# A change to a kernel

A Trainium2 kernel in Tile for eight cores. Each change is traced through the code before it is run; then its result is given, and at the end why.

## The reference

~~~python
import jax, jax.numpy as jnp
from jax import lax
import numpy as np
D_MODEL = 2048
BATCH = 1
SEQ = 512
DEPTH = 1
CHUNK = 64
WINDOW = 128
WINDOW_CHUNKS = WINDOW // CHUNK
ROPE_THETA = 10000.0
EPS = 1e-6
Q_BLOCK = 128
MASK_VALUE = -1e30
A_HEADS = 16
A_KV_HEADS = 2
A_HEAD_DIM = 64
A_WIDTH = A_HEADS * A_HEAD_DIM
B_HEADS = 8
B_Q_LORA = 512
B_KV_LORA = 256
B_NOPE = 128
B_ROPE = 64
B_V = 128
B_WIDTH = B_HEADS * B_V
MIX_WIDTH = A_WIDTH + B_WIDTH
A_Q_COLS = A_WIDTH
A_K_COLS = A_KV_HEADS * A_HEAD_DIM
A_V_COLS = A_KV_HEADS * A_HEAD_DIM
A_G_COLS = A_WIDTH
B_CQ_COLS = B_Q_LORA
B_CKV_COLS = B_KV_LORA
B_KR_COLS = B_ROPE
B_G_COLS = B_WIDTH
IN_COLS = A_Q_COLS + A_K_COLS + A_V_COLS + A_G_COLS + B_CQ_COLS + B_CKV_COLS + B_KR_COLS + B_G_COLS
kernel_name = "hybrid_swa_sink_mla_gated_block"
def rms_norm(x, w):
    xf = x.astype(jnp.float32)
    y = xf * lax.rsqrt(jnp.mean(xf * xf, axis=-1, keepdims=True) + EPS)
    return (y * w.astype(jnp.float32)).astype(x.dtype)
def rope_tables(positions, dim):
    inv_freq = 1.0 / (ROPE_THETA ** (jnp.arange(0, dim, 2, dtype=jnp.float32) / dim))
    ang = positions.astype(jnp.float32)[:, None] * inv_freq[None, :]
    return jnp.cos(ang), jnp.sin(ang)
def apply_rope(t, cos, sin):
    half = t.shape[-1] // 2
    t1, t2 = t[..., :half], t[..., half:]
    c = cos[None, :, None, :].astype(t.dtype)
    s = sin[None, :, None, :].astype(t.dtype)
    return jnp.concatenate([t1 * c - t2 * s, t2 * c + t1 * s], axis=-1)
def split_columns(h):
    sizes = [A_Q_COLS, A_K_COLS, A_V_COLS, A_G_COLS, B_CQ_COLS, B_CKV_COLS, B_KR_COLS, B_G_COLS]
    offs = [int(o) for o in np.cumsum(sizes)[:-1]]
    return jnp.split(h, offs, axis=-1)
def swa_sink_attention(q, k, v, sinks):
    bsz, seq = q.shape[0], q.shape[1]
    n_chunks = seq // CHUNK
    groups = A_HEADS // A_KV_HEADS
    qc = q.reshape(bsz, n_chunks, CHUNK, A_KV_HEADS, groups, A_HEAD_DIM)
    def band(t):
        tc = t.reshape(bsz, n_chunks, CHUNK, A_KV_HEADS, A_HEAD_DIM)
        shifted = [jnp.pad(tc, ((0, 0), (j, 0), (0, 0), (0, 0), (0, 0)))[:, :n_chunks]
                   for j in range(WINDOW_CHUNKS - 1, -1, -1)]
        return jnp.concatenate(shifted, axis=2)
    kb, vb = band(k), band(v)
    scale = A_HEAD_DIM ** -0.5
    scores = jnp.einsum('bcqhgd,bckhd->bhgcqk', qc, kb).astype(jnp.float32) * scale
    chunk_idx = jnp.arange(n_chunks)[:, None]
    back = (WINDOW_CHUNKS - 1) - jnp.arange(WINDOW_CHUNKS * CHUNK)[None, :] // CHUNK
    valid = (chunk_idx - back) >= 0
    scores = jnp.where(valid[None, None, None, :, None, :], scores, MASK_VALUE)
    sink = jnp.broadcast_to(
        sinks.astype(jnp.float32).reshape(A_KV_HEADS, groups)[None, :, :, None, None, None],
        scores.shape[:-1] + (1,))
    probs = jax.nn.softmax(jnp.concatenate([scores, sink], axis=-1), axis=-1)[..., :-1]
    out = jnp.einsum('bhgcqk,bckhd->bcqhgd', probs.astype(v.dtype), vb)
    return out.reshape(bsz, seq, A_WIDTH)
def mla_attention(q_nope, q_rope, k_nope, k_rope, v):
    bsz, seq = q_nope.shape[0], q_nope.shape[1]
    n_blocks = seq // Q_BLOCK
    scale = (B_NOPE + B_ROPE) ** -0.5
    k_chunk = jnp.arange(seq) // CHUNK
    def to_blocks(t):
        return jnp.moveaxis(t.reshape((bsz, n_blocks, Q_BLOCK) + t.shape[2:]), 1, 0)
    def one_block(args):
        qn, qr, blk = args
        s = (jnp.einsum('bqhd,bkhd->bhqk', qn, k_nope)
             + jnp.einsum('bqhd,bkd->bhqk', qr, k_rope)).astype(jnp.float32) * scale
        q_chunk = (blk * Q_BLOCK + jnp.arange(Q_BLOCK)) // CHUNK
        allowed = k_chunk[None, :] <= q_chunk[:, None]
        s = jnp.where(allowed[None, None], s, MASK_VALUE)
        p = jax.nn.softmax(s, axis=-1)
        return jnp.einsum('bhqk,bkhd->bqhd', p.astype(v.dtype), v)
    out = lax.map(one_block, (to_blocks(q_nope), to_blocks(q_rope), jnp.arange(n_blocks)))
    out = jnp.moveaxis(out, 0, 1)
    return out.reshape(bsz, seq, B_WIDTH)
def setup_float32(seed: int = 0) -> dict:
    key = jax.random.key(0)
    ks = jax.random.split(key, 10)
    f32 = jnp.float32
    x = jax.random.normal(ks[0], (BATCH, SEQ, D_MODEL), f32)
    norm_in_w = 1.0 + 0.02 * jax.random.normal(ks[1], (D_MODEL,), f32)
    w_in = jax.random.normal(ks[2], (D_MODEL, IN_COLS), f32) * D_MODEL ** -0.5
    sinks_a = jax.random.normal(ks[3], (A_HEADS,), f32)
    q_a_norm_w = 1.0 + 0.02 * jax.random.normal(ks[4], (B_Q_LORA,), f32)
    w_q_b = jax.random.normal(ks[5], (B_Q_LORA, B_HEADS * (B_NOPE + B_ROPE)), f32) * B_Q_LORA ** -0.5
    kv_a_norm_w = 1.0 + 0.02 * jax.random.normal(ks[6], (B_KV_LORA,), f32)
    w_kv_b = jax.random.normal(ks[7], (B_KV_LORA, B_HEADS * (B_NOPE + B_V)), f32) * B_KV_LORA ** -0.5
    w_out = jax.random.normal(ks[8], (MIX_WIDTH, D_MODEL), f32) * MIX_WIDTH ** -0.5
    final_norm_w = 1.0 + 0.02 * jax.random.normal(ks[9], (D_MODEL,), f32)
    return {"x": x, "norm_in_w": norm_in_w, "w_in": w_in, "sinks_a": sinks_a,
            "q_a_norm_w": q_a_norm_w, "w_q_b": w_q_b, "kv_a_norm_w": kv_a_norm_w,
            "w_kv_b": w_kv_b, "w_out": w_out, "final_norm_w": final_norm_w}
def reference_float32(x, norm_in_w, w_in, sinks_a, q_a_norm_w, w_q_b, kv_a_norm_w, w_kv_b, w_out, final_norm_w):
    bsz, seq = x.shape[0], x.shape[1]
    positions = jnp.arange(seq, dtype=jnp.int32)
    cos_a, sin_a = rope_tables(positions, A_HEAD_DIM)
    cos_b, sin_b = rope_tables(positions, B_ROPE)
    for _ in range(DEPTH):
        h = rms_norm(x, norm_in_w)
        proj = jnp.einsum('bsd,dc->bsc', h, w_in)
        a_q, a_k, a_v, a_g, b_cq, b_ckv, b_kr, b_g = split_columns(proj)
        qa = apply_rope(a_q.reshape(bsz, seq, A_HEADS, A_HEAD_DIM), cos_a, sin_a)
        ka = apply_rope(a_k.reshape(bsz, seq, A_KV_HEADS, A_HEAD_DIM), cos_a, sin_a)
        va = a_v.reshape(bsz, seq, A_KV_HEADS, A_HEAD_DIM)
        out_a = swa_sink_attention(qa, ka, va, sinks_a) * jax.nn.silu(a_g)
        qb = jnp.einsum('bsr,rc->bsc', rms_norm(b_cq, q_a_norm_w), w_q_b)
        qb = qb.reshape(bsz, seq, B_HEADS, B_NOPE + B_ROPE)
        qb_nope = qb[..., :B_NOPE]
        qb_rope = apply_rope(qb[..., B_NOPE:], cos_b, sin_b)
        kvb = jnp.einsum('bsr,rc->bsc', rms_norm(b_ckv, kv_a_norm_w), w_kv_b)
        kvb = kvb.reshape(bsz, seq, B_HEADS, B_NOPE + B_V)
        kb_nope, vb = kvb[..., :B_NOPE], kvb[..., B_NOPE:]
        kb_rope = apply_rope(b_kr[:, :, None, :], cos_b, sin_b)[:, :, 0, :]
        out_b = mla_attention(qb_nope, qb_rope, kb_nope, kb_rope, vb) * jax.nn.silu(b_g)
        mixed = jnp.concatenate([out_a, out_b], axis=-1)
        x = x + jnp.einsum('bsc,cd->bsd', mixed, w_out)
    return rms_norm(x, final_norm_w)
_drawn_inputs = setup_float32
def setup_float32(seed=0):
    import zlib
    import numpy as np
    out = dict(_drawn_inputs(seed))
    spreads = {}
    factors = {'norm_in_w': 8.0,
     'sinks_a': 8.0,
     'q_a_norm_w': 8.0,
     'kv_a_norm_w': 8.0,
     'final_norm_w': 2.786}
    for name, (base, spread) in spreads.items():
        noise = np.random.default_rng([zlib.crc32(name.encode()), seed]).standard_normal(out[name].shape)
        drawn = base * np.exp(spread * noise) if base else spread * noise
        out[name] = __import__('jax').numpy.asarray(drawn.astype(out[name].dtype))
    for name, factor in factors.items():
        out[name] = (out[name] * factor).astype(out[name].dtype)
    return out
def setup_inputs():
    return {k: jnp.asarray(v).astype(jnp.bfloat16) for k, v in setup_float32(0).items()}
def reference(**inputs):
    out = reference_float32(**{k: v.astype(jnp.float32) for k, v in inputs.items()})
    return jax.tree.map(lambda v: v.astype(jnp.bfloat16), out)
~~~

## The kernel

This version passes the check below.

~~~python
import numpy as np
import concourse.bass as bass
from concourse import mybir
from concourse.libnrt import PhysicalAddress
from concourse.replica_groups import get_dma_mask_from_physical, logical_to_physical_core_id
F32 = mybir.dt.float32
F16 = mybir.dt.float16
BF16 = mybir.dt.bfloat16
ALU = mybir.AluOpType
ACTF = mybir.ActivationFunctionType
AX = mybir.AxisListType
GROUPS = [list(range(8))]
EPS = 1e-6
S = 512
P = 128
ALL8 = ("core_a", "core_b", "hbm")
G4 = ("core_b", "hbm")
TILE_OF = {(0, 0): 0, (1, 0): 1, (1, 1): 2, (0, 1): 3}
SCHEDULE = """
selects lat_mm0 mine_ev lat_send0 loads_a lat_sq0 lat_mm1 lat_send1 loads_b kr_mm lat_sq1
q_0 lsq_mm kr_rot lsq_send loads_c exp_table kr_rope loads_d
q_4 full_mm q_8 v_order full1 full0 rq q_12 rk_dg kr_order k_mm q_raw rqp kn_mm k_raw wqr_cp q_rot qn_mm q_sin
k_rope rk_mm qn_ev q_cos qr_mm q_bd rk_ev vb_mm qr_ev kn_ev A1S vb_ev g3_0 A1M qr_rot A0S va_mm qr_rope g2_0
A1X A0M B1S1 va_ev g2_4 A1N A0X B1S0 B1M1 A1T B1M0 g2_8 B1X1 A0N B1X0 B0S0 g2_12 B0M0 B1N1 B0S1 B0X0 A1E g3_4
g2_th B0M1 A1V g2_sil A0T B0X1 g3_8 B1N0 A0E A1G B1T0 B0N0 B1T1 B1E0 A0V B0N1 g3_12 B1E1 A0G B0T0 B0T1 g3_th
B1V0 B0E0 B1V1 B0E1 B0V0 g3_sil o2a sqrt_table B1G B0V1 o3a B0G o0a o3b o2b ys3 o0b ys2 o1a ys0 o1b yf3 ys1
yf2 yf0 yf1
"""
ON_VECTOR = ('A1E', 'B0E0', 'k_raw', 'q_raw', 'qr_ev')
def input_shard_spec():
    return {
        "w_q_b": (None, G4),
        "w_kv_b": (None, G4),
        "w_out": (None, ALL8),
        "sinks_a": (G4,),
        "final_norm_w": (ALL8,),
    }
def _tables():
    pos = np.arange(S, dtype=np.float32)
    inv = (1.0 / (np.float32(10000.0) ** (np.arange(0, 64, 2, dtype=np.float32) / np.float32(64)))).astype(np.float32)
    ang = pos[:, None] * inv[None, :]
    cos = np.concatenate([np.cos(ang).T] * 4, 0)
    sin = np.concatenate([np.sin(ang).T] * 4, 0)
    rot = np.zeros((P, P), np.float32)
    for m in range(P):
        if m % 64 < 32:
            rot[m + 32, m] = -1.0
        else:
            rot[m - 32, m] = 1.0
    eye = np.eye(P, dtype=np.float32)
    small = np.concatenate([eye, 0.5 * eye, rot], 1)
    full = np.concatenate([cos, sin], 1)[0:32]
    mask = []
    for hf in range(2):
        toks = np.concatenate([np.arange(P) + P * hf, np.arange(P) + P * (3 - hf)])
        m = np.zeros((8, 3 * P), np.float32)
        for j in range(2):
            for q in range(P):
                m[toks[P * j + q] // 64, P * j + q] = 1.0
        if hf == 0:
            m[0, 2 * P:] = 1.0
        mask.append(m)
    f = lambda a: np.ascontiguousarray(a).astype(np.float16)
    return f(small), f(full), f(np.concatenate(mask, 0))
def kernel(tc, ins, outs):
    with tc.sbuf_pool(name="sb", bufs=1) as sb, tc.psum_pool(name="ps", bufs=8) as pp, tc.manual_schedule():
        _body(tc, ins, outs, sb, pp)
def _body(tc, ins, outs, sb, pp):
    nc = tc.nc
    out = outs[0]
    x, w_in = ins["x"], ins["w_in"]
    names = ("small", "full", "mask")
    small_d, full_d, mask_d = [nc.inline_tensor(a, "tab_" + n) for a, n in zip(_tables(), names)]
    def bank(name):
        return pp.tile([P, 512], F32, name=name, tag="b")
    def st(shape, dt, name):
        return sb.tile(shape, dt, name=name)
    xs = st([P, 2, 2048], BF16, "xs")
    W = [st([P, 16, 256], BF16, f"w{i}") for i in range(4)]
    Wkr = st([P, 16, 64], BF16, "wkr")
    small = st([P, 3 * P], F16, "small")
    full32 = st([32, 1024], F16, "full32")
    maskL = st([8, 3 * P], F16, "maskL")
    nrm = st([32, P], BF16, "nrm")
    wqb = st([P, 4, 384], BF16, "wqb")
    wkvb = st([P, 2, 512], BF16, "wkvb")
    wout = st([P, 16, 256], BF16, "wout")
    xsl = st([P, 4, 256], BF16, "xsl")
    fwB = st([P, 256], BF16, "fwb")
    skb = st([P, 4], BF16, "skb")
    ident = small[:, 0:P]
    hident = small[:, P:2 * P]
    rotm = small[:, 2 * P:3 * P]
    ones16 = st([P, 256], F16, "ones16")
    nc.vector.memset(ones16[:], 1.0)
    nw = st([P, 24], F32, "nw")
    nc.vector.memset(nw[:], 1.0)
    act0 = st([P, 1], F32, "act0")
    nc.scalar.dma_start(out=small[:], in_=small_d[:, :])
    nc.scalar.dma_start(out=wkvb[:], in_=ins["w_kv_b"].rearrange("(k p) c -> p k c", p=P))
    nc.scalar.activation(out=act0[:], in_=nw[:, 0:1], func=ACTF.Sqrt)
    nc.scalar.dma_start(out=nrm[0:16, :], in_=ins["norm_in_w"].rearrange("(k p) -> k p", p=P))
    nc.scalar.dma_start(out=full32[:], in_=full_d[:, :])
    r = nc.sync.partition_id()
    hf = nc.sync.snap(r // 4)
    g = nc.sync.snap(r % 4)
    tA = nc.sync.snap(hf * P)
    tB = nc.sync.snap(384 - hf * P)
    win_v = w_in.rearrange("(k p) c -> p k c", p=P)
    for j, off in enumerate((tA, tB)):
        for c in range(2):
            nc.sync.dma_start(out=xs[:, j, 1024 * c:1024 * c + 1024], in_=x[0, bass.ds(off, P), 1024 * c:1024 * c + 1024])
    lat_off = nc.sync.snap(g * 256 + 2304 - ((g + 1) // 4) * 2048, min_val=1024, max_val=2816)
    g256 = nc.sync.snap(g * 256)
    for c in range(4):
        nc.sync.dma_start(out=W[0][:, 4 * c:4 * c + 4, :], in_=win_v[:, 4 * c:4 * c + 4, bass.ds(lat_off, 256)])
    nc.sync.dma_start(out=Wkr[:], in_=win_v[:, :, 3072:3136])
    nc.sync.dma_start(out=W[1][:, 0:12, :], in_=win_v[:, 0:12, bass.ds(g256, 256)])
    mhalf = st([P, 4], F32, "mhalf")
    nc.gpsimd.memset(mhalf[:], -0.5)
    pid_g = nc.gpsimd.partition_id()
    nc.gpsimd.dma_start(out=nrm[16:20, :], in_=ins["q_a_norm_w"].rearrange("(k p) -> k p", p=P))
    nc.gpsimd.dma_start(out=nrm[20:22, :], in_=ins["kv_a_norm_w"].rearrange("(k p) -> k p", p=P))
    nc.gpsimd.dma_start(out=maskL[:], in_=mask_d[bass.ds(nc.gpsimd.snap((pid_g // 4) * 8), 8), :])
    nc.gpsimd.dma_start(out=skb[:], in_=ins["sinks_a"][:].unsqueeze(0).broadcast_to([P, 4]))
    epsc = st([P, 1], F32, "epsc")
    nc.vector.memset(epsc[:], EPS)
    onesb = st([P, 1], BF16, "onesb")
    nc.vector.memset(onesb[:], 1.0)
    maskR = st([8, S], BF16, "maskR")
    kbm = st([8, S], F32, "kbm")
    nc.vector.memset(kbm[:], -1e30)
    maskA = st([8, 64], BF16, "maskA")
    nc.vector.memset(maskA[:], -1e30)
    Qbd = st([P, 2, 4, P], F16, "Qbd")
    nc.vector.memset(Qbd[:], 0.0)
    kTp = st([P, 64 + S], F16, "kTp")
    nc.vector.memset(kTp[:, 0:64], 0.0)
    vTp = st([P, 64 + S], F16, "vTp")
    nc.vector.memset(vTp[:, 0:64], 0.0)
    nc.gpsimd.affine_select(out=maskR[:].rearrange("p (c k) -> p c k", k=64), in_=kbm[:].rearrange("p (c k) -> p c k", k=64),
                            pattern=[[1, 8], [0, 64]], compare_op=ALU.is_gt, fill=0.0, base=0, channel_multiplier=-1)
    lat = st([P, 4, P], F16, "lat")
    latA = st([P, 8, 512], F16, "latA")
    lsq = st([P, 4], F32, "lsq")
    lsqA = st([P, 8, 4], F32, "lsqA")
    krs = st([P, 64], F16, "krs")
    krA = st([P, 8, 64], F16, "krA")
    mA = [st([P, 2, P], F16, f"mA{j}") for j in range(2)]
    mB = [st([P, 2, P], F16, f"mB{j}") for j in range(2)]
    mAA = [st([P, 8, 256], F16, f"mAA{j}") for j in range(2)]
    mBA = [st([P, 8, 256], F16, f"mBA{j}") for j in range(2)]
    ysd = [st([P, 129], F32, f"ysd{t}") for t in range(4)]
    yA = [st([P, 8, 129], F32, f"yA{t}") for t in range(4)]
    with tc.collective(replica_groups=GROUPS, shared_outs=[latA[:, :, 0:256], latA[:, :, 256:512]] + [t[:] for t in [lsqA, krA] + mAA + mBA + yA], sems=12) as cc:
        sems = list(cc.sems)
        def bcast(dst, src):
            s = sems.pop(0)
            dst = dst if isinstance(dst, bass.AP) else dst[:]
            inc = cc.remote_dma_broadcast_einops(dst, src, remote_sem=s, repeat="R p f -> S p R f")
            cc.wait_inc(s, inc, acquire=[dst])
        def gather(dst, src):
            sem = sems.pop(0)
            for arm in tc.SwitchCoreId([mybir.EngineType.Pool], n=128):
                rank = arm.logical % 8
                chip = [logical_to_physical_core_id(arm.logical - rank + i) for i in range(8)]
                to = PhysicalAddress.from_phys(chip[0])
                masks = [get_dma_mask_from_physical(c, chip[0]) for c in chip]
                cc.remote_dma(dst[:, rank, :], src, remote_sem=sem, pid=to.pnc, routing_id=to.rid, dma_engine_mask=masks[rank])
                if rank == 0:
                    cc.wait_inc(sem, sum(m.bit_count() for m in masks), acquire=[dst[:]])
        pid = nc.partition_id()
        pids = [e.partition_id() for e in (nc.vector, nc.scalar, nc.sync)]
        hft = nc.tensor.snap(pid // 4)
        gt = nc.tensor.snap(pid % 4)
        gv = nc.vector.snap(pid % 4)
        woff = [nc.tensor.snap(hft * P), nc.tensor.snap(384 - hft * P)]
        warm = bank("warm")
        def keep_warm(n):
            for _ in range(n):
                nc.tensor.matmul(warm[:, 0:256], ones16[:, 0:P], ones16[:], start=True, stop=True)
        keep_warm(12)
        full = st([P, 1024], F16, "full")
        mine = st([P, 512], F16, "mine")
        rep = st([32, 4, 32], F16, "rep")
        nc.vector.tensor_copy(out=rep[:], in_=ident[0:32, 0:32].unsqueeze(1).broadcast_to([32, 4, 32]))
        def b2(ap):
            return ap.unsqueeze(1).broadcast_to([P, 2, 256])
        hT = st([P, 16, 256], F16, "hT")
        ssq = st([P, 2, 4], F32, "ssq")
        ms = st([P, 2], F32, "ms")
        rin = st([P, 2], F32, "rin")
        dgx = st([P, 2, P], F16, "dgx")
        junka = st([P, 512], BF16, "junka")
        junkv = st([P, 512], BF16, "junkv")
        def xsq(j, c):
            nc.scalar.activation(out=junka[:], in_=xs[:, j, 1024 * c:1024 * c + 512], func=ACTF.Square, accum_out=ssq[:, j, 2 * c:2 * c + 1])
            xv = xs[:, j, 1024 * c + 512:1024 * c + 1024]
            nc.vector.scalar_tensor_tensor(out=junkv[:], in0=xv, scalar=1.0, in1=xv, op0=ALU.mult, op1=ALU.mult, accum_out=ssq[:, j, 2 * c + 1:2 * c + 2])
        def xrin(j):
            nc.vector.tensor_reduce(out=ms[:, j:j + 1], in_=ssq[:, j, :], axis=AX.X, op=ALU.add)
            nc.scalar.activation(out=rin[:, j:j + 1], in_=ms[:, j:j + 1], func=ACTF.Sqrt, scale=1.0 / 2048, bias=epsc[:])
        def xdg(j):
            nc.vector.reciprocal(out=rin[:, j:j + 1], in_=rin[:, j:j + 1])
            nc.vector.tensor_scalar(out=dgx[:, j, :], in0=ident, scalar1=rin[:, j:j + 1], scalar2=None, op0=ALU.mult)
        tpx = {}
        def xtr(j):
            for c in range(4):
                tpx[j, c] = tp = bank(f"tp{j}{c}")
                for k in range(4):
                    kt = 4 * c + k
                    nc.tensor.matmul(tp[:, P * k:P * k + P], xs[:, j, P * kt:P * kt + P], dgx[:, j, :], start=True, stop=True)
        def xev(j, c, eng):
            tp = tpx[j, c]
            if eng == "v":
                nc.vector.tensor_tensor(out=hT[:, 4 * c:4 * c + 4, P * j:P * j + P], in0=tp[:].rearrange("p (k q) -> p k q", q=P),
                                        in1=nw[:, 4 * c:4 * c + 4].unsqueeze(2).broadcast_to([P, 4, P]), op=ALU.mult)
            else:
                for k in range(4):
                    kt = 4 * c + k
                    nc.scalar.mul(hT[:, kt, P * j:P * j + P], tp[:, P * k:P * k + P], nw[:, kt:kt + 1])
        repv = rep[:].rearrange("p a b -> p (a b)")
        mps = bank("mps")
        for i in range(2):
            for j in range(2):
                nc.tensor.matmul(mps[:, 256 * i + P * j:256 * i + P * j + P], repv, full32[:, 512 * i:512 * i + 512][:, bass.ds(woff[j], P)], start=True, stop=True)
        nps = bank("nps")
        nc.tensor.matmul(nps[:, 0:22], nrm[0:22, :], ident[0:22, 0:22], start=True, stop=True)
        keep_warm(14)
        xsq(0, 0)
        xsq(0, 1)
        xrin(0)
        xsq(1, 0)
        xdg(0)
        xtr(0)
        xsq(1, 1)
        xrin(1)
        nc.vector.tensor_copy(out=nw[:, 0:22], in_=nps[:, 0:22])
        xdg(1)
        xev(0, 0, "s")
        xev(0, 1, "v")
        lps = [[bank(f"lps{j}{cb}") for cb in range(2)] for j in range(2)]
        def latmm(j, c):
            for kt in range(4 * c, 4 * c + 4):
                for cb in range(2):
                    nc.tensor.matmul(lps[j][cb][:, 0:P], W[0][:, kt, P * cb:P * cb + P], hT[:, kt, P * j:P * j + P], start=kt == 0, stop=kt == 15)
        xtr(1)
        lw = st([P, 2], F32, "lw")
        xev(0, 2, "v")
        xev(0, 3, "s")
        xev(1, 0, "v")
        xev(1, 1, "v")
        xev(1, 2, "s")
        xev(1, 3, "v")
        nc.vector.tensor_copy(out=lw[:], in_=nw[:, bass.ds(nc.vector.snap(gv * 2 + 16), 2)])
        T = {}
        steps = {}
        def step(f):
            steps[f.__name__] = f
            return f
        def nat(t):
            v = t.rearrange("p (t k) -> p t k", k=P)
            return v[:, 0:4:3, :], v[:, 1:3, :]
        def latk(gg, cb, f):
            return latA[:, 4 * f + gg, :].rearrange("p (j c t) -> p j c t", j=2, c=2)[:, :, cb, :]
        @step
        def mine_ev():
            nc.scalar.copy(out=mine[:], in_=mps[:])
        @step
        def full_mm():
            T["f"] = [bank(f"fps{i}") for i in range(2)]
            for i in range(2):
                nc.tensor.matmul(T["f"][i][:], repv, full32[:, 512 * i:512 * i + 512], start=True, stop=True)
        for i in range(2):
            steps[f"full{i}"] = lambda i=i: ev(f"full{i}", full[:, 512 * i:512 * i + 512], T["f"][i][:])
        def ev(name, o, i):
            (nc.vector.tensor_copy if name in ON_VECTOR else nc.scalar.copy)(out=o, in_=i)
        sql = st([P, 2, 256], BF16, "sql")
        rk2 = st([P, 2], F32, "rk2")
        def lat_send(j):
            nc.scalar.mul(lat[:, 2 * j, :], lps[j][0][:, 0:P], lw[:, 0:1])
            nc.vector.tensor_scalar(out=lat[:, 2 * j + 1, :], in0=lps[j][1][:, 0:P], scalar1=lw[:, 1:2], scalar2=None, op0=ALU.mult)
            bcast(latA[:, :, 256 * j:256 * j + 256], lat[:, 2 * j:2 * j + 2, :].rearrange("p a b -> p (a b)"))
        def lat_sq(j):
            js = slice(P * j, P * j + P)
            for cb in range(2):
                nc.scalar.activation(out=sql[:, cb, js], in_=lps[j][cb][:, 0:P], func=ACTF.Square)
        for j in range(2):
            steps[f"lat_mm{j}"] = lambda j=j: [latmm(j, c) for c in range(4)]
            steps[f"lat_send{j}"] = lambda j=j: lat_send(j)
            steps[f"lat_sq{j}"] = lambda j=j: lat_sq(j)
        @step
        def lsq_mm():
            T["sps"] = sps = bank("sps")
            for j in range(2):
                for cb in range(2):
                    nc.tensor.matmul(sps[:, j:j + 1], sql[:, cb, P * j:P * j + P], onesb[:], start=cb == 0, stop=cb == 1)
        @step
        def lsq_send():
            sps = T["sps"]
            nc.scalar.activation(out=rk2[:], in_=sps[:, 0:2], func=ACTF.Sqrt, scale=1.0 / 256, bias=epsc[:])
            nc.vector.tensor_copy(out=lsq[:, 0:2], in_=sps[:, 0:2])
            nc.vector.reciprocal(out=lsq[:, 2:4], in_=rk2[:])
            bcast(lsqA, lsq[:])
        def wload(i, k0, k1, gate=None):
            base = {1: 0, 2: 1280, 3: 3136}[i]
            if gate is not None:
                nc.vector.tensor_copy(out=W[i][:, k0, 0:1], in_=gate)
            nc.sync.dma_start(out=W[i][:, k0:k1, :], in_=win_v[:, k0:k1, bass.ds(nc.sync.snap(g256 + base), 256)])
        @step
        def loads_a():
            wload(1, 12, 16, lat[:, 1, 0:1])
        @step
        def loads_b():
            wload(2, 0, 4, lat[:, 3, 0:1])
        @step
        def loads_c():
            wload(2, 4, 8, lsq[:, 2:3])
        @step
        def loads_d():
            nc.vector.tensor_copy(out=wqb[0:64, 0, 0:1], in_=krs[0:64, 32:33])
            nc.sync.dma_start(out=wqb[:], in_=ins["w_q_b"].rearrange("(k p) c -> p k c", p=P))
            wload(2, 8, 16)
            wload(3, 0, 8)
            wload(3, 8, 16)
            nc.sync.dma_start(out=xsl[:], in_=x[0].rearrange("(t p) c -> p t c", p=P)[:, :, bass.ds(nc.sync.snap(r * 256), 256)])
            nc.sync.dma_start(out=fwB[:], in_=ins["final_norm_w"][:].unsqueeze(0).broadcast_to([P, 256]))
            wout_v = ins["w_out"].rearrange("(k p) c -> p k c", p=P)
            for c in range(2):
                nc.sync.dma_start(out=wout[:, 8 * c:8 * c + 8, :], in_=wout_v[:, 8 * c:8 * c + 8, :])
        @step
        def exp_table():
            act1 = st([P, 1], F32, "act1")
            nc.scalar.activation(out=act1[:], in_=act0[:], func=ACTF.Exp)
        krw = st([64, 64], F16, "krw")
        kt1 = st([64, 64], F16, "kt1")
        kt2 = st([64, 64], F16, "kt2")
        g64 = nc.vector.snap(gv * 64)
        @step
        def kr_mm():
            krp = bank("krp")
            for kt in range(16):
                nc.tensor.matmul(krp[0:64, 0:64], Wkr[:, kt, :], hT[:, kt, bass.ds(nc.tensor.snap(gt * 64), 64)], start=kt == 0, stop=kt == 15)
            nc.scalar.copy(out=krw[:], in_=krp[0:64, 0:64])
        @step
        def kr_rot():
            T["krr"] = krr = bank("krr")
            nc.tensor.matmul(krr[0:64, 0:64], rotm[0:64, 0:64], krw[:], start=True, stop=True)
        @step
        def kr_rope():
            krr = T["krr"]
            nc.vector.tensor_tensor(out=kt1[:], in0=krw[:], in1=mine[0:64, 0:256][:, bass.ds(g64, 64)], op=ALU.mult)
            nc.vector.tensor_tensor(out=kt2[:], in0=krr[0:64, 0:64], in1=mine[0:64, 256:512][:, bass.ds(g64, 64)], op=ALU.mult)
            for h in range(2):
                nc.vector.tensor_tensor(out=krs[64 * h:64 * h + 64, :], in0=kt1[:], in1=kt2[:], op=ALU.add)
            bcast(krA, krs[:])
        krT = st([P, S], F16, "krT")
        @step
        def kr_order():
            krT_v = krT[:].rearrange("p (c k) -> p c k", k=64)
            nc.gpsimd.tensor_copy(out=krT_v[:, 0:2, :], in_=krA[:, 0:2, :])
            nc.gpsimd.tensor_copy(out=krT_v[:, 2:6, :], in_=krA[:, 4:8, :])
            nc.gpsimd.tensor_copy(out=krT_v[:, 6:8, :], in_=krA[:, 2:4, :])
        sel = st([P, 3, 2, 64], F16, "sel")
        sk4 = st([P, 2, 2], F32, "sk4")
        nsk4 = st([P, 2, 2], F32, "nsk4")
        def selm(i):
            return sel[:, i].rearrange("p a b -> p (a b)")
        @step
        def selects():
            kvo = nc.gpsimd.snap(((pid % 4) // 2) * 64)
            for i, (src, f) in enumerate(((ident, 0.125), (rotm, 0.125), (ident, 1.0))):
                for a in range(2):
                    nc.gpsimd.tensor_scalar(out=sel[:, i, a, :], in0=src[:, bass.ds(kvo, 64)], scalar1=f, scalar2=None, op0=ALU.mult)
            for h in range(2):
                pr = slice(64 * h, 64 * h + 64)
                sv = skb[pr, :].rearrange("p (a b) -> p b a", b=2)[:, h:h + 1, :].broadcast_to([64, 2, 2])
                nc.gpsimd.tensor_copy(out=sk4[pr], in_=sv)
                nc.gpsimd.tensor_scalar(out=nsk4[pr], in0=sv, scalar1=-1.0, scalar2=None, op0=ALU.mult)
        qraw = st([P, 2, 256], F16, "qraw")
        qt1 = st([P, 2, 256], F16, "qt1")
        qt2 = st([P, 2, 256], F16, "qt2")
        def qproj(k0):
            if k0 == 0:
                T["q"] = [bank("qps0"), bank("qps1")]
            for kt in range(k0, k0 + 4):
                for cb in range(2):
                    nc.tensor.matmul(T["q"][cb][:, 0:256], W[1][:, kt, P * cb:P * cb + P], hT[:, kt, :], start=kt == 0, stop=kt == 15)
        for k0 in range(0, 16, 4):
            steps[f"q_{k0}"] = lambda k0=k0: qproj(k0)
        @step
        def q_raw():
            for cb in range(2):
                ev("q_raw", qraw[:, cb, :], T["q"][cb][:, 0:256])
        @step
        def q_cos():
            nc.vector.tensor_tensor(out=qt1[:], in0=qraw[:], in1=b2(mine[:, 0:256]), op=ALU.mult)
        @step
        def q_rot():
            T["qrot"] = bank("qrot")
            nc.tensor.matmul(T["qrot"][:], rotm, qraw[:].rearrange("p a b -> p (a b)"), start=True, stop=True)
        @step
        def q_sin():
            nc.vector.tensor_tensor(out=qt2[:], in0=T["qrot"][:].rearrange("p (a b) -> p a b", a=2), in1=b2(mine[:, 256:512]), op=ALU.mult)
        @step
        def q_bd():
            for h in range(2):
                pr = slice(64 * h, 64 * h + 64)
                nc.vector.tensor_tensor(out=Qbd[pr, :, :, 64 * h:64 * h + 64], in0=qt1[pr].rearrange("p a (c q) -> p a c q", q=64),
                                        in1=qt2[pr].rearrange("p a (c q) -> p a c q", q=64), op=ALU.add)
        k16 = st([P, 2, S], F16, "k16")
        ka = st([P, S], F16, "ka")
        kb = st([P, S], F16, "kb")
        VA = st([P, 4, P], F16, "VA")
        @step
        def v_order():
            for f in range(2):
                nc.gpsimd.tensor_copy(out=nat(vTp[:, 64:])[f], in_=latk(3, 1, f))
        @step
        def k_mm():
            T["k"] = [bank("kps"), bank("kps2")]
            for i in range(2):
                for f in range(2):
                    nc.tensor.matmul(nat(T["k"][i][:])[f], selm(i), latk(3, 0, f), start=True, stop=True)
        @step
        def k_raw():
            if "k_raw" in ON_VECTOR:
                nc.vector.tensor_tensor(out=ka[:], in0=T["k"][0][:], in1=full[:, 0:512], op=ALU.mult)
                nc.vector.tensor_tensor(out=kb[:], in0=T["k"][1][:], in1=full[:, 512:1024], op=ALU.mult)
                return
            for i in range(2):
                nc.scalar.copy(out=k16[:, i, :], in_=T["k"][i][:])
        @step
        def k_rope():
            if "k_raw" not in ON_VECTOR:
                nc.vector.tensor_tensor(out=ka[:], in0=k16[:, 0, :], in1=full[:, 0:512], op=ALU.mult)
                nc.vector.tensor_tensor(out=kb[:], in0=k16[:, 1, :], in1=full[:, 512:1024], op=ALU.mult)
            nc.vector.tensor_tensor(out=kTp[:, 64:], in0=ka[:], in1=kb[:], op=ALU.add)
        @step
        def va_mm():
            T["va"] = vps = bank("vps")
            for j in range(2):
                for c in range(2):
                    nc.tensor.matmul(vps[:, P * (2 * j + c):P * (2 * j + c) + P], vTp[:, bass.ds(nc.tensor.snap(woff[j] + 64 * c), P)], selm(2), start=True, stop=True)
        @step
        def va_ev():
            ev("va_ev", VA[:], T["va"][:].rearrange("p (a b) -> p a b", a=4))
        rk = st([P, 4], F32, "rk")
        dgk = st([P, 4, P], F16, "dgk")
        rkB = st([P, S], F16, "rkB")
        rqs = st([P, 2], F32, "rqs")
        sq2 = st([P, 2, 2], F32, "sq2")
        @step
        def rk_dg():
            nc.vector.tensor_copy(out=rk[:, 0:4:3], in_=lsqA[:, 2, 2:4])
            nc.vector.tensor_copy(out=rk[:, 1:3], in_=lsqA[:, 6, 2:4])
            for t in range(4):
                nc.vector.tensor_scalar(out=dgk[:, t, :], in0=ident, scalar1=rk[:, t:t + 1], scalar2=None, op0=ALU.mult)
        @step
        def rk_mm():
            T["rk"] = bank("rkp")
            nc.tensor.matmul(T["rk"][:], ones16[:, 0:P], dgk[:].rearrange("p t k -> p (t k)"), start=True, stop=True)
        @step
        def rk_ev():
            ev("rk_ev", rkB[:], T["rk"][:])
        @step
        def rq():
            hfv = nc.vector.snap((pid // 4) * 4)
            nc.vector.tensor_copy(out=sq2[:], in_=lsqA[:, bass.ds(hfv, 2), 0:2])
            nc.vector.tensor_tensor(out=rqs[:], in0=sq2[:, 0, :], in1=sq2[:, 1, :], op=ALU.add)
            nc.vector.tensor_scalar(out=rqs[:], in0=rqs[:], scalar1=192.0 / 512, scalar2=192.0 * EPS, op0=ALU.mult, op1=ALU.add)
        @step
        def rqp():
            nc.gpsimd.tensor_tensor(out=rqs[:], in0=rqs[:], in1=mhalf[:, 0:2], op=ALU.pow)
        wkv_v = wkvb[:].rearrange("p k (h c) -> p k h c", h=2)
        wq_v = wqb[:].rearrange("p k (h c) -> p k h c", h=2)
        kn = st([P, 2, S], F16, "kn")
        VB = st([P, 4, 256], F16, "VB")
        wqr = st([P, 4, P], BF16, "wqr")
        qrw = st([P, 256], F16, "qrw")
        qn = st([P, 2, 256], F16, "qn")
        r1 = st([P, 256], F16, "r1")
        r2 = st([P, 256], F16, "r2")
        qr = st([P, 256], F16, "qr")
        slots = (nc.tensor.snap(hft * 4), nc.tensor.snap(hft * 4 + 1))
        def cq(k):
            v = latA[:, bass.ds(slots[k // 2], 1), :].rearrange("p o (j c t) -> p (o j) c t", j=2, c=2)
            return v[:, :, k % 2, :]
        @step
        def kn_mm():
            T["kn"] = [bank("knp0"), bank("knp1")]
            for h in range(2):
                for f in range(2):
                    for k in range(2):
                        nc.tensor.matmul(nat(T["kn"][h][:])[f], wkvb[:, k, 256 * h:256 * h + P], latk(2, k, f), start=k == 0, stop=k == 1)
        @step
        def kn_ev():
            for h in range(2):
                nc.vector.tensor_tensor(out=kn[:, h, :], in0=T["kn"][h][:], in1=rkB[:], op=ALU.mult)
        @step
        def vb_mm():
            T["vb"] = [bank("vbp0"), bank("vbp1")]
            for f in range(2):
                for j in range(2):
                    for k in range(2):
                        nc.tensor.matmul(T["vb"][f][:, 256 * j:256 * j + 256], latk(2, k, f)[:, j, :], wkv_v[:, k, :, P:256], start=k == 0, stop=k == 1)
        @step
        def vb_ev():
            for f in range(2):
                for j in range(2):
                    t = TILE_OF[(f, j)]
                    v = T["vb"][f][:, 256 * j:256 * j + 256]
                    if "vb_ev" in ON_VECTOR:
                        nc.vector.tensor_scalar(out=VB[:, t, :], in0=v, scalar1=rk[:, t:t + 1], scalar2=None, op0=ALU.mult)
                    else:
                        nc.scalar.mul(VB[:, t, :], v, rk[:, t:t + 1])
        @step
        def wqr_cp():
            nc.gpsimd.tensor_copy(out=wqr[:].rearrange("p k (h c) -> p k h c", h=2), in_=wq_v[:, :, :, P:192])
        @step
        def qr_mm():
            T["qr"] = bank("qrp")
            for k in range(4):
                nc.tensor.matmul(T["qr"][:, 0:256], wqr[:, k, :], cq(k), start=k == 0, stop=k == 3)
        @step
        def qn_mm():
            T["qn"] = bank("qnp")
            for h in range(2):
                for k in range(4):
                    nc.tensor.matmul(T["qn"][:, 256 * h:256 * h + 256], wq_v[:, k, h, 0:P], cq(k), start=k == 0, stop=k == 3)
        @step
        def qr_ev():
            ev("qr_ev", qrw[:], T["qr"][:, 0:256])
        @step
        def qn_ev():
            ev("qn_ev", qn[:], T["qn"][:].rearrange("p (a b) -> p a b", a=2))
        @step
        def qr_rot():
            T["qrr"] = bank("qrr")
            nc.tensor.matmul(T["qrr"][:, 0:256], rotm, qrw[:], start=True, stop=True)
        @step
        def qr_rope():
            nc.vector.tensor_tensor(out=r1[:], in0=qrw[:], in1=mine[:, 0:256], op=ALU.mult)
            nc.vector.tensor_tensor(out=r2[:], in0=T["qrr"][:, 0:256], in1=mine[:, 256:512], op=ALU.mult)
            nc.vector.tensor_tensor(out=qr[:], in0=r1[:], in1=r2[:], op=ALU.add)
        gps = {}
        th = {i: st([P, 2, 256], F16, f"th{i}") for i in (2, 3)}
        sil = {i: st([P, 2, 256], F16, f"sil{i}") for i in (2, 3)}
        def gate_mm(i, k0):
            if k0 == 0:
                gps[i] = [bank(f"gp{i}0"), bank(f"gp{i}1")]
            for kt in range(k0, k0 + 4):
                for cb in range(2):
                    nc.tensor.matmul(gps[i][cb][:, 0:256], W[i][:, kt, P * cb:P * cb + P], hT[:, kt, :], start=kt == 0, stop=kt == 15)
        def gate_th(i):
            for cb in range(2):
                nc.scalar.activation(out=th[i][:, cb, :], in_=gps[i][cb][:, 0:256], func=ACTF.Tanh, scale=0.5)
        def gate_sil(i):
            for cb in range(2):
                nc.vector.scalar_tensor_tensor(out=sil[i][:, cb, :], in0=th[i][:, cb, :], scalar=1.0, in1=gps[i][cb][:, 0:256], op0=ALU.add, op1=ALU.mult)
        for i in (2, 3):
            for k0 in (0, 4, 8, 12):
                steps[f"g{i}_{k0}"] = lambda i=i, k0=k0: gate_mm(i, k0)
            steps[f"g{i}_th"] = lambda i=i: gate_th(i)
            steps[f"g{i}_sil"] = lambda i=i: gate_sil(i)
        def attn_a(j):
            nm, l, es = [st([P, 4], F32, f"{n}A{j}") for n in ("nm", "l", "es")]
            pa, dg, pt = [st([P, 4, P], F16, f"{n}A{j}") for n in ("pa", "dg", "pt")]
            b = {}
            def S_():
                b["s"] = sp = bank(f"sA{j}")
                for c in range(2):
                    for hp in range(2):
                        u = 2 * c + hp
                        o = sp[:, P * u:P * u + P]
                        m = j == 0 and c == 0
                        nc.tensor.matmul(o, Qbd[:, hp, 2 * j + c, :], kTp[:, bass.ds(nc.tensor.snap(woff[j] + 64 * c), P)], start=True, stop=not m)
                        if m:
                            nc.tensor.matmul(o[:, 0:64], maskL[:, 2 * P:3 * P], maskA[:], start=False, stop=True)
            def M():
                nc.vector.tensor_reduce(out=nm[:], in_=b["s"][:].rearrange("p (c k) -> p c k", k=P), axis=AX.X, op=ALU.max, negate=True)
                nc.vector.tensor_tensor(out=nm[:], in0=nm[:], in1=nsk4[:].rearrange("p a b -> p (a b)"), op=ALU.min)
                nc.vector.tensor_tensor(out=es[:], in0=nm[:], in1=sk4[:].rearrange("p a b -> p (a b)"), op=ALU.add)
            def X():
                for u in range(4):
                    nc.scalar.activation(out=pa[:, u, :], in_=b["s"][:, P * u:P * u + P], func=ACTF.Exp, bias=nm[:, u:u + 1], accum_out=l[:, u:u + 1])
                nc.scalar.activation(out=es[:], in_=es[:], func=ACTF.Exp)
            def N():
                nc.vector.tensor_tensor(out=l[:], in0=l[:], in1=es[:], op=ALU.add)
                nc.vector.reciprocal(out=l[:], in_=l[:])
                for u in range(4):
                    nc.vector.tensor_scalar(out=dg[:, u, :], in0=hident, scalar1=l[:, u:u + 1], scalar2=None, op0=ALU.mult)
            def T_():
                b["t"] = bank(f"ptA{j}")
                for u in range(4):
                    nc.tensor.matmul(b["t"][:, P * u:P * u + P], pa[:, u, :], dg[:, u, :], start=True, stop=True)
            def E():
                ev(f"A{j}E", pt[:], b["t"][:].rearrange("p (c k) -> p c k", k=P))
            def V():
                b["o"] = bank(f"oA{j}")
                for c in range(2):
                    nc.tensor.matmul(b["o"][:, 256 * c:256 * c + 256], VA[:, 2 * j + c, :], pt[:, 2 * c:2 * c + 2, :].rearrange("p a b -> p (a b)"), start=True, stop=True)
            def G():
                for h in range(2):
                    pr = slice(64 * h, 64 * h + 64)
                    nc.vector.tensor_tensor(
                        out=mA[j][pr].rearrange("p a (c q) -> p c a q", c=2),
                        in0=b["o"][pr].rearrange("p (c a k) -> p c a k", c=2, a=2)[:, :, :, 64 * h:64 * h + 64],
                        in1=sil[2][pr, :, P * j:P * j + P].rearrange("p a (c q) -> p c a q", c=2), op=ALU.mult)
                bcast(mAA[j], mA[j][:].rearrange("p a b -> p (a b)"))
            for n, f in (("S", S_), ("M", M), ("X", X), ("N", N), ("T", T_), ("E", E), ("V", V), ("G", G)):
                steps[f"A{j}{n}"] = f
        def attn_b(j):
            n = 256 * (j + 1)
            nb = n // P
            qs = slice(P * j, P * j + P)
            nm, l = [st([P, 2], F32, f"{m}B{j}") for m in ("nm", "l")]
            pb, pt = [st([P, 2, n], F16, f"{m}B{j}") for m in ("pb", "pt")]
            dg = st([P, 2, P], F16, f"dgB{j}")
            b = {}
            def S_(h):
                b["s", h] = bank(f"sB{j}{h}")
                o = b["s", h][:, 0:n]
                pr = slice(64 * h, 64 * h + 64)
                nc.tensor.matmul(o, qn[:, h, qs], kn[:, h, 0:n], start=True, stop=False)
                nc.tensor.matmul(o[:, n - 256:n], maskL[:, qs], maskR[:, n - 256:n], start=False, stop=False)
                nc.tensor.matmul(o, qr[pr, qs], krT[pr, 0:n], start=False, stop=True)
            def M(h):
                nc.vector.tensor_reduce(out=nm[:, h:h + 1], in_=b["s", h][:, 0:n], axis=AX.X, op=ALU.max, negate=True)
                nc.vector.tensor_scalar(out=nm[:, h:h + 1], in0=nm[:, h:h + 1], scalar1=rqs[:, j:j + 1], scalar2=None, op0=ALU.mult)
            def X(h):
                nc.scalar.activation(out=pb[:, h, :], in_=b["s", h][:, 0:n], func=ACTF.Exp, bias=nm[:, h:h + 1], scale=rqs[:, j:j + 1], accum_out=l[:, h:h + 1])
            def N(h):
                nc.vector.reciprocal(out=l[:, h:h + 1], in_=l[:, h:h + 1])
                nc.vector.tensor_scalar(out=dg[:, h, :], in0=hident, scalar1=l[:, h:h + 1], scalar2=None, op0=ALU.mult)
            def T_(h):
                b["t", h] = bank(f"ptB{j}{h}")
                for k in range(nb):
                    nc.tensor.matmul(b["t", h][:, P * k:P * k + P], pb[:, h, P * k:P * k + P], dg[:, h, :], start=True, stop=True)
            def E(h):
                ev(f"B{j}E{h}", pt[:, h, :], b["t", h][:, 0:n])
            def V(h):
                if "o" not in b:
                    b["o"] = bank(f"oB{j}")
                for k in range(nb):
                    nc.tensor.matmul(b["o"][:, P * h:P * h + P], VB[:, k, P * h:P * h + P], pt[:, h, P * k:P * k + P], start=k == 0, stop=k == nb - 1)
            def G():
                nc.vector.tensor_tensor(out=mB[j][:], in0=b["o"][:, 0:256].rearrange("p (h q) -> p h q", h=2), in1=sil[3][:, :, qs], op=ALU.mult)
                bcast(mBA[j], mB[j][:].rearrange("p a b -> p (a b)"))
            for n_, f in (("S", S_), ("M", M), ("X", X), ("N", N), ("T", T_), ("E", E), ("V", V)):
                for h in range(2):
                    steps[f"B{j}{n_}{h}"] = lambda f=f, h=h: f(h)
            steps[f"B{j}G"] = G
        for j in range(2):
            attn_a(j)
            attn_b(j)
        @step
        def sqrt_table():
            act2 = st([P, 1], F32, "act2")
            nc.scalar.activation(out=act2[:], in_=epsc[:], func=ACTF.Sqrt)
        yp = {}
        def omm(t, half):
            f, j = {v: k for k, v in TILE_OF.items()}[t]
            if half == 0:
                yp[t] = bank(f"y{t}")
                nc.tensor.matmul(yp[t][:, 0:256], ident, xsl[:, t, :], start=True, stop=False)
            m = (mAA, mBA)[half][j]
            for gg in range(4):
                for a in range(2):
                    i = 8 * half + 2 * gg + a
                    nc.tensor.matmul(yp[t][:, 0:256], m[:, 4 * f + gg, P * a:P * a + P], wout[:, i, :], start=False, stop=i == 15)
        def ysend(t):
            jk = st([P, 256], BF16, f"jk{t}")
            nc.scalar.activation(out=jk[:], in_=yp[t][:, 0:256], func=ACTF.Square, accum_out=ysd[t][:, 128:129])
            nc.vector.tensor_tensor(out=ysd[t][:, 0:128].bitcast(BF16), in0=yp[t][:, 0:256], in1=fwB[:], op=ALU.mult)
            gather(yA[t], ysd[t][:])
        def yfin(t):
            rs = st([P, 2], F32, f"rs{t}")
            sj = st([P, 8], F32, f"sj{t}")
            of = st([P, 8, 256], BF16, f"of{t}")
            with tc.If(pids[1] == 0):
                nc.scalar.activation(out=sj[:], in_=yA[t][:, :, 128:129].rearrange("p r o -> p (r o)"), func=ACTF.Copy, accum_out=rs[:, 0:1])
                nc.scalar.activation(out=rs[:, 1:2], in_=rs[:, 0:1], func=ACTF.Sqrt, scale=1.0 / 2048, bias=epsc[:])
            with tc.If(pids[0] == 0):
                nc.vector.reciprocal(out=rs[:, 1:2], in_=rs[:, 1:2])
                nc.vector.tensor_scalar(out=of[:], in0=yA[t][:, :, 0:128].bitcast(BF16), scalar1=rs[:, 1:2], scalar2=None, op0=ALU.mult)
            with tc.If(pids[2] == 0):
                nc.sync.dma_start(out=out[0, P * t:P * t + P, :], in_=of[:].rearrange("p r c -> p (r c)"))
        for t in range(4):
            for half in range(2):
                steps[f"o{t}{'ab'[half]}"] = lambda t=t, half=half: omm(t, half)
            steps[f"ys{t}"] = lambda t=t: ysend(t)
            steps[f"yf{t}"] = lambda t=t: yfin(t)
        for n in SCHEDULE.split():
            steps.pop(n)()
        assert not steps, list(steps)
~~~

## The check

Each version is built for the chip and then run in the instruction-level simulator with its race detector on. The run must end, and the outputs must be finite and agree with the reference within bounds. A version can fail by a data race, a semaphore race, a deadlock, NaN or inf, wrong values, a read of memory that it has not written, or a refusal by the build. The simulator fills memory that was never written with NaN and refuses most reads of bytes that still belong to an earlier tile. Tile gives a tile its slot at its first write; tiles of one tag take their slots in the order in which the code first writes them, while other ready work may be reordered; a deadlock over slots is found when the kernel is built.

## Change 1, to the kernel above

~~~diff
--- before.py
+++ after.py
@@ -17,9 +17,9 @@
 G4 = ("core_b", "hbm")
 TILE_OF = {(0, 0): 0, (1, 0): 1, (1, 1): 2, (0, 1): 3}
 SCHEDULE = """
-selects lat_mm0 mine_ev lat_send0 loads_a lat_sq0 lat_mm1 lat_send1 loads_b kr_mm lat_sq1
+selects lat_mm0 lat_send0 loads_a lat_sq0 lat_mm1 lat_send1 loads_b kr_mm lat_sq1
 q_0 lsq_mm kr_rot lsq_send loads_c exp_table kr_rope loads_d
-q_4 full_mm q_8 v_order full1 full0 rq q_12 rk_dg kr_order k_mm q_raw rqp kn_mm k_raw wqr_cp q_rot qn_mm q_sin
+q_4 q_8 v_order rq q_12 rk_dg kr_order k_mm q_raw rqp kn_mm k_raw wqr_cp q_rot qn_mm q_sin
 k_rope rk_mm qn_ev q_cos qr_mm q_bd rk_ev vb_mm qr_ev kn_ev A1S vb_ev g3_0 A1M qr_rot A0S va_mm qr_rope g2_0
 A1X A0M B1S1 va_ev g2_4 A1N A0X B1S0 B1M1 A1T B1M0 g2_8 B1X1 A0N B1X0 B0S0 g2_12 B0M0 B1N1 B0S1 B0X0 A1E g3_4
 g2_th B0M1 A1V g2_sil A0T B0X1 g3_8 B1N0 A0E A1G B1T0 B0N0 B1T1 B1E0 A0V B0N1 g3_12 B1E1 A0G B0T0 B0T1 g3_th
@@ -97,7 +97,6 @@
     nc.vector.memset(nw[:], 1.0)
     act0 = st([P, 1], F32, "act0")
     nc.scalar.dma_start(out=small[:], in_=small_d[:, :])
-    nc.scalar.dma_start(out=wkvb[:], in_=ins["w_kv_b"].rearrange("(k p) c -> p k c", p=P))
     nc.scalar.activation(out=act0[:], in_=nw[:, 0:1], func=ACTF.Sqrt)
     nc.scalar.dma_start(out=nrm[0:16, :], in_=ins["norm_in_w"].rearrange("(k p) -> k p", p=P))
     nc.scalar.dma_start(out=full32[:], in_=full_d[:, :])
@@ -116,6 +115,7 @@
         nc.sync.dma_start(out=W[0][:, 4 * c:4 * c + 4, :], in_=win_v[:, 4 * c:4 * c + 4, bass.ds(lat_off, 256)])
     nc.sync.dma_start(out=Wkr[:], in_=win_v[:, :, 3072:3136])
     nc.sync.dma_start(out=W[1][:, 0:12, :], in_=win_v[:, 0:12, bass.ds(g256, 256)])
+    nc.sync.dma_start(out=wkvb[:], in_=ins["w_kv_b"].rearrange("(k p) c -> p k c", p=P))
     mhalf = st([P, 4], F32, "mhalf")
     nc.gpsimd.memset(mhalf[:], -0.5)
     pid_g = nc.gpsimd.partition_id()
@@ -150,8 +150,7 @@
     mB = [st([P, 2, P], F16, f"mB{j}") for j in range(2)]
     mAA = [st([P, 8, 256], F16, f"mAA{j}") for j in range(2)]
     mBA = [st([P, 8, 256], F16, f"mBA{j}") for j in range(2)]
-    ysd = [st([P, 129], F32, f"ysd{t}") for t in range(4)]
-    yA = [st([P, 8, 129], F32, f"yA{t}") for t in range(4)]
+    yA = [st([P, 8, 258], BF16, f"yA{t}") for t in range(4)]
     with tc.collective(replica_groups=GROUPS, shared_outs=[latA[:, :, 0:256], latA[:, :, 256:512]] + [t[:] for t in [lsqA, krA] + mAA + mBA + yA], sems=12) as cc:
         sems = list(cc.sems)
         def bcast(dst, src):
@@ -159,16 +158,17 @@
             dst = dst if isinstance(dst, bass.AP) else dst[:]
             inc = cc.remote_dma_broadcast_einops(dst, src, remote_sem=s, repeat="R p f -> S p R f")
             cc.wait_inc(s, inc, acquire=[dst])
-        def gather(dst, src):
+        def gather(dst):
             sem = sems.pop(0)
             for arm in tc.SwitchCoreId([mybir.EngineType.Pool], n=128):
                 rank = arm.logical % 8
                 chip = [logical_to_physical_core_id(arm.logical - rank + i) for i in range(8)]
                 to = PhysicalAddress.from_phys(chip[0])
                 masks = [get_dma_mask_from_physical(c, chip[0]) for c in chip]
-                cc.remote_dma(dst[:, rank, :], src, remote_sem=sem, pid=to.pnc, routing_id=to.rid, dma_engine_mask=masks[rank])
                 if rank == 0:
-                    cc.wait_inc(sem, sum(m.bit_count() for m in masks), acquire=[dst[:]])
+                    cc.wait_inc(sem, sum(m.bit_count() for m in masks[1:]), acquire=[dst[:, 1:8, :]])
+                else:
+                    cc.remote_dma(dst[:, rank, :].bitcast(F32), dst[:, 0, :].bitcast(F32), remote_sem=sem, pid=to.pnc, routing_id=to.rid, dma_engine_mask=masks[rank])
         pid = nc.partition_id()
         pids = [e.partition_id() for e in (nc.vector, nc.scalar, nc.sync)]
         hft = nc.tensor.snap(pid // 4)
@@ -227,12 +227,18 @@
         nps = bank("nps")
         nc.tensor.matmul(nps[:, 0:22], nrm[0:22, :], ident[0:22, 0:22], start=True, stop=True)
         keep_warm(14)
+        def mine_ev():
+            nc.scalar.copy(out=mine[:], in_=mps[:])
         xsq(0, 0)
         xsq(0, 1)
+        mine_ev()
         xrin(0)
         xsq(1, 0)
         xdg(0)
         xtr(0)
+        fps = [bank(f"fps{i}") for i in range(2)]
+        for i in range(2):
+            nc.tensor.matmul(fps[i][:], repv, full32[:, 512 * i:512 * i + 512], start=True, stop=True)
         xsq(1, 1)
         xrin(1)
         nc.vector.tensor_copy(out=nw[:, 0:22], in_=nps[:, 0:22])
@@ -253,6 +259,8 @@
         xev(1, 2, "s")
         xev(1, 3, "v")
         nc.vector.tensor_copy(out=lw[:], in_=nw[:, bass.ds(nc.vector.snap(gv * 2 + 16), 2)])
+        for i in range(2):
+            nc.scalar.copy(out=full[:, 512 * i:512 * i + 512], in_=fps[i][:])
         T = {}
         steps = {}
         def step(f):
@@ -263,16 +271,6 @@
             return v[:, 0:4:3, :], v[:, 1:3, :]
         def latk(gg, cb, f):
             return latA[:, 4 * f + gg, :].rearrange("p (j c t) -> p j c t", j=2, c=2)[:, :, cb, :]
-        @step
-        def mine_ev():
-            nc.scalar.copy(out=mine[:], in_=mps[:])
-        @step
-        def full_mm():
-            T["f"] = [bank(f"fps{i}") for i in range(2)]
-            for i in range(2):
-                nc.tensor.matmul(T["f"][i][:], repv, full32[:, 512 * i:512 * i + 512], start=True, stop=True)
-        for i in range(2):
-            steps[f"full{i}"] = lambda i=i: ev(f"full{i}", full[:, 512 * i:512 * i + 512], T["f"][i][:])
         def ev(name, o, i):
             (nc.vector.tensor_copy if name in ON_VECTOR else nc.scalar.copy)(out=o, in_=i)
         sql = st([P, 2, 256], BF16, "sql")
@@ -671,19 +669,19 @@
                     nc.tensor.matmul(yp[t][:, 0:256], m[:, 4 * f + gg, P * a:P * a + P], wout[:, i, :], start=False, stop=i == 15)
         def ysend(t):
             jk = st([P, 256], BF16, f"jk{t}")
-            nc.scalar.activation(out=jk[:], in_=yp[t][:, 0:256], func=ACTF.Square, accum_out=ysd[t][:, 128:129])
-            nc.vector.tensor_tensor(out=ysd[t][:, 0:128].bitcast(BF16), in0=yp[t][:, 0:256], in1=fwB[:], op=ALU.mult)
-            gather(yA[t], ysd[t][:])
+            nc.scalar.activation(out=jk[:], in_=yp[t][:, 0:256], func=ACTF.Square, accum_out=yA[t][:, 0, 256:258].bitcast(F32))
+            nc.vector.tensor_tensor(out=yA[t][:, 0, 0:256], in0=yp[t][:, 0:256], in1=fwB[:], op=ALU.mult)
+            gather(yA[t])
         def yfin(t):
             rs = st([P, 2], F32, f"rs{t}")
             sj = st([P, 8], F32, f"sj{t}")
             of = st([P, 8, 256], BF16, f"of{t}")
             with tc.If(pids[1] == 0):
-                nc.scalar.activation(out=sj[:], in_=yA[t][:, :, 128:129].rearrange("p r o -> p (r o)"), func=ACTF.Copy, accum_out=rs[:, 0:1])
+                nc.scalar.activation(out=sj[:], in_=yA[t][:, :, 256:258].bitcast(F32).rearrange("p r o -> p (r o)"), func=ACTF.Copy, accum_out=rs[:, 0:1])
                 nc.scalar.activation(out=rs[:, 1:2], in_=rs[:, 0:1], func=ACTF.Sqrt, scale=1.0 / 2048, bias=epsc[:])
             with tc.If(pids[0] == 0):
                 nc.vector.reciprocal(out=rs[:, 1:2], in_=rs[:, 1:2])
-                nc.vector.tensor_scalar(out=of[:], in0=yA[t][:, :, 0:128].bitcast(BF16), scalar1=rs[:, 1:2], scalar2=None, op0=ALU.mult)
+                nc.vector.tensor_scalar(out=of[:], in0=yA[t][:, :, 0:256], scalar1=rs[:, 1:2], scalar2=None, op0=ALU.mult)
             with tc.If(pids[2] == 0):
                 nc.sync.dma_start(out=out[0, P * t:P * t + P, :], in_=of[:].rearrange("p r c -> p (r c)"))
         for t in range(4):
~~~

### Trace

1. Hunks, in order.
- `SCHEDULE` loses `mine_ev`, `full_mm`, `full1`, `full0`.
- The `wkvb` load moves from the scalar queue to the sync queue, behind `W[1][:, 0:12, :]`.
- `ysd` goes; `yA[t]` becomes BF16 `[P, 8, 258]` in place of F32 `[P, 8, 129]`.
- `gather(dst)`: rank 0 only waits, for `masks[1:]`, acquiring `dst[:, 1:8, :]`; other ranks send row 0 of their own `yA[t]`.
- `mine_ev` becomes a plain function called after `xsq(0, 1)`; `fps0`, `fps1` (tag `b`) are written after `xtr(0)`.
- Their copies to `full` follow the `lw` copy; the old steps are deleted.
- `ysend` writes row 0 of `yA[t]`; `yfin` reads the new views.

2. Names. The list ends in `steps.pop(n)()` and `assert not steps`. Four names leave the schedule, and the same four registrations leave the code, so no KeyError and no remainder. `T["f"]` had readers only in the removed lambdas. `mine` and `full` are made before the prologue, beside `rep`. `mine_ev` is defined after `mps` and before its call. Names close.

3. `wkvb`. Its only writer is now the sync DMA, on an HWDGE queue, still a plain BF16 copy with no cast. First readers are `kn_mm` and `vb_mm`. Nothing between writes those bytes, and the sync DMAs ahead of it in the prologue carry no gate. The completion wait before `kn_mm` follows from the tile's tracked write, whichever queue issues it. Closed.

4. Does the moved PSUM work fit eight banks? First-write order: `warm`, `mps`, `nps`, `tp00`, `tp01`, `tp02`, `tp03`: seven. `fps0` is the eighth. `fps1`, the ninth, needs a release: `warm` has its last access in `keep_warm(14)`, which precedes all of this. Live then: `mps`, `nps`, four `tp0*`, two `fps`.

5. `xtr(1)` needs four more.
- `tp10`: `mps`, last read by `mine_ev`, now ahead of `xrin(0)` on ScalarE.
- `tp11`: `nps`, last read by the `nw` copy before `xdg(1)`.
- `tp12`: `tp00`, read by `xev(0, 0, "s")`, written before `xtr(1)`.
- `tp13`: `tp01`, read by `xev(0, 1, "v")`, also before.

Live: `tp02`, `tp03`, `fps0`, `fps1`, `tp10..13`: exactly eight. The `lps` tiles have been named but not yet written, so hold nothing. Had `mine_ev` stayed in the schedule, `mps` would still have been live here; it was moved.

6. Onward: `lat_mm0` first writes `lps00`, `lps01`; `tp02` and `tp03` are read by `xev(0, 2, "v")` and `xev(0, 3, "s")` earlier. `lat_mm1` takes two more, and by then `tp10..13` and both `fps` have readers issued. `krp` follows after `lat_sq0` has read `lps00`, `lps01`. Later banks meet two fewer tiles than formerly, since `fps` no longer sits between `q_4` and `q_12`.

7. Can the engine queues cycle here? ScalarE: `xsq(0,0)`, `xsq(0,1)`, `mine_ev` (waits for `mps` matmuls, which need `full32` and `rep`), then `rin`. `full32` was issued on the scalar queue before the activations in question, and `rep` is a VectorE copy ahead of the `xsq` work. TensorE reaches `mps` with no need of `rin`. TensorE then waits for `dgx` 0, which VectorE makes from `rin`; ScalarE gets there after `mine_ev`. The `fps` matmuls need only `repv` and `full32`. The `full` copies stand after `xev(1, 2, "s")`, which needs `tp12`, which needs step 5's releases and `dgx` 1, made by `xdg(1)` from the `rin` of `xrin(1)`, both earlier in their queues. No cycle.

8. Bank conflict? `mine_ev` reads the `mps` bank, and TensorE writes `tp0*` in others; `tp10` may reuse that bank only after the read's release. The PSUM rule of the Trainium skill is per bank and quadrant, and distinct live tiles here have distinct banks. `fps[i][:]` is 512 fp32, 2 KiB, one bank. Closed.

9. Readers of `mine` and `full`: `kr_rope`, `q_cos`, `q_sin`, `qr_rope` read `mine`; `k_raw` reads `full`. Both are written far earlier, under those names.

10. Layout of `yA`. A row is 258 x 2 = 516 bytes, as 129 x 4 was. Rank offset r·516 is a multiple of 4: 516 for r = 1, 2064 for r = 4, 3612 for r = 7. `[:, 0, 256:258].bitcast(F32)` is bytes 512 to 515, one fp32, matching `accum_out`. `yfin` reads `[P, 8, 1]` fp32 with step 129. The BF16 product, 256 elements, fills bytes 0 to 511. The send bitcasts both sides to F32, 129 elements each, so no cast.

11. Semaphore. Formerly all eight ranks sent and rank 0 waited for the sum over eight masks. Now rank 0 sends nothing, ranks 1 to 7 send, and the wait is over `masks[1:]`: each sender uses `masks[rank]`, the same seven. No excess, no shortfall. Count of semaphores: two `lat`, `lsq`, `kr`, two `mAA`, two `mBA`, four gathers = 12, `sems=12`.

12. Does rank 0's own row arrive before `yfin` reads it? Row 0 is written locally by ScalarE (bytes 512 to 515) and VectorE (0 to 511). The ScalarE sum reads column 256:258 of all rows, so depends on its own engine's write and on Pool's acquire of rows 1 to 7; VectorE's `of` reads its own engine's row 0 and the acquired rows. Tile tracks those writes directly through `yA[t]`, so dropping row 0 from `acquire` leaves no untracked writer.

13. Could a peer overwrite row 0, or a send read it early? Targets are `dst[:, rank, :]` with rank 1 to 7 on core 0; no remote write names row 0 anywhere. On a sender, source row 0 is read by the remote DMA after the two local writes, through the tile dependency inside its own arm. Nothing writes `yA[t]` again, each t having its tile. Disjoint bytes on both sides.

14. One question stays open: `yA[t]` is listed whole in `shared_outs`, yet row 0 is written locally and only `dst[:, 1:8, :]` is acquired. The body of `tc.collective` is not printed. Sub-slices as remote destinations already occur in the code before the change; a partial acquire does not. The Trainium skill does not say. No printed line makes it an error.

15. Weighing: banks fit exactly, counts match, bytes are disjoint and aligned. The riskiest new access is the local write to row 0 of a shared tile; `cc.wait_inc(sem, sum(m.bit_count() for m in masks[1:]), acquire=[dst[:, 1:8, :]])` together with the tracked local writes covers every row read. The forecast is that the version passes, the residual risk being a builder check or race report on that tile.

Verdict before the run: it passes the check (chance of passing: 77 in 100).

### Result

The version passed the check.

## Why change 1 passed

A near version produced NaN or inf:

~~~text
concourse.bass_interp.WorkerFailure: Worker process crashed during simulation: 2 (exit code 1), 3 (exit code 1), 8 (exit code 1)
Worker 2 raised bass_rust.NonfiniteError: yA3_181 has 1 nan elements, 0.0030281007751937986%
(The other workers' errors are in this exception's `raised`, and on stderr.)
~~~

From that version to this one:

~~~diff
--- before.py
+++ after.py
@@ -98,5 +98,4 @@
     act0 = st([P, 1], F32, "act0")
     nc.scalar.dma_start(out=small[:], in_=small_d[:, :])
-    nc.scalar.dma_start(out=wkvb[:], in_=ins["w_kv_b"].rearrange("(k p) c -> p k c", p=P))
     nc.scalar.activation(out=act0[:], in_=nw[:, 0:1], func=ACTF.Sqrt)
     nc.scalar.dma_start(out=nrm[0:16, :], in_=ins["norm_in_w"].rearrange("(k p) -> k p", p=P))
@@ -117,4 +116,5 @@
     nc.sync.dma_start(out=Wkr[:], in_=win_v[:, :, 3072:3136])
     nc.sync.dma_start(out=W[1][:, 0:12, :], in_=win_v[:, 0:12, bass.ds(g256, 256)])
+    nc.sync.dma_start(out=wkvb[:], in_=ins["w_kv_b"].rearrange("(k p) c -> p k c", p=P))
     mhalf = st([P, 4], F32, "mhalf")
     nc.gpsimd.memset(mhalf[:], -0.5)
@@ -169,5 +169,5 @@
                     cc.wait_inc(sem, sum(m.bit_count() for m in masks[1:]), acquire=[dst[:, 1:8, :]])
                 else:
-                    cc.remote_dma(dst[:, rank, :], dst[:, 0, :], remote_sem=sem, pid=to.pnc, routing_id=to.rid, dma_engine_mask=masks[rank])
+                    cc.remote_dma(dst[:, rank, :].bitcast(F32), dst[:, 0, :].bitcast(F32), remote_sem=sem, pid=to.pnc, routing_id=to.rid, dma_engine_mask=masks[rank])
         pid = nc.partition_id()
         pids = [e.partition_id() for e in (nc.vector, nc.scalar, nc.sync)]
~~~

Each row of `yA[t]` mixes two kinds of data: 256 BF16 products, and one fp32 sum of squares stored in `yA[t][:, 0, 256:258].bitcast(F32)`. Read as BF16, the low half of that sum is an arbitrary bit pattern. When its exponent bits are all ones, with some mantissa bit set, it is a NaN, although the sum is finite.

The near version sent `dst[:, 0, :]` as BF16. Its message, `yA3_181 has 1 nan elements, 0.0030281007751937986%`, means one element in 33024, which is 128 x 258: a row viewed as BF16 over 128 partitions. The message names no instruction, but in the code only the send takes a BF16 operand of that size. The pass rules out the products, which `yfin` reads as BF16 into the checked output, and a NaN upper half would make the fp32 sum itself NaN. So the NaN is the low half of one partition's sum.

The line that keeps this version right is `cc.remote_dma(dst[:, rank, :].bitcast(F32), dst[:, 0, :].bitcast(F32), ...)`. It moves the same 516 bytes as 129 fp32 words. The sum is then one finite word, and a word built from two finite BF16 products takes its exponent from the upper one, so it is finite too. The moved `wkvb` load does not touch these bytes.

The deciding rule, that the simulator tests an operand's values for finiteness in the view's dtype, is shown by the message's element count together with the pass of the fp32 view. A copy moves the same bytes under either view, so the near version's fault would be the checker's alone (not run on a chip).

The trace in hindsight. The forecast was right, but the deciding risk was only half seen. Step 10 had the right line and read it only as "129 elements each, so no cast", without asking what the sum's bits are as BF16.

Step 12, "Pool's acquire of rows 1 to 7": `cc.wait_inc` executes nothing on Pool; the later reads of those rows wait for the count. Step 1, "rank 0 only waits", errs likewise: that arm only declares the count.

Step 14, "a partial acquire does not": `bcast` already acquires the tile `latA` in halves, but `shared_outs` lists each half as its own entry, so acquiring part of a listed entry is indeed new here. The pass settles its doubt about acquiring only `dst[:, 1:8, :]` and writing row 0 locally.

The bank, byte and semaphore counts in steps 4, 5, 10 and 11 recount correctly.

To carry over. When a change packs an fp32 value into a BF16 buffer, check the dtype of the view in every later copy or send: the low half of a finite fp32 word can read as NaN in BF16 and trip the simulator's finiteness check.
